# A change to a kernel

A Trainium2 kernel in Tile. Each change is traced through the code before it is run; then its result is given, and at the end why.

## The reference

~~~python
import math
import jax, jax.numpy as jnp
from jax import lax
import numpy as np
D_MODEL = 1024
BATCH = 1
SEQ = 512
DEPTH = 2
N_MIXERS = 2
N_HEADS = 4
QK_DIM = D_MODEL // (2 * N_HEADS)
V_DIM = D_MODEL // N_HEADS
CHUNK = 128
GATE_CAP = 15.0
CONV_WIDTH = 3
D_FF = 4 * D_MODEL
EPS = 1e-6
N_MLSTM_LAYERS = (DEPTH + 1) // 2
N_CONV_LAYERS = DEPTH // 2
QK_COLS = N_HEADS * QK_DIM
MLSTM_IN = 2 * QK_COLS + 2 * D_MODEL + 2 * N_HEADS
CONV_IN = 3 * D_MODEL
kernel_name = "hybrid_mlstm_shortconv_sqrelu"
def rms_norm(x, g):
    xf = x.astype(jnp.float32)
    y = xf * lax.rsqrt(jnp.mean(xf * xf, axis=-1, keepdims=True) + EPS)
    return (y * g.astype(jnp.float32)).astype(x.dtype)
def mlstm_mixer(x, w_in, b_gates, g_hnorm, w_out):
    B_, S, _ = x.shape
    nc = S // CHUNK
    proj = x @ w_in
    q, k, v, o, gates = jnp.split(
        proj, [QK_COLS, 2 * QK_COLS, 2 * QK_COLS + D_MODEL, 2 * QK_COLS + 2 * D_MODEL], axis=-1)
    f32 = jnp.float32
    q = q.astype(f32).reshape(B_, S, N_HEADS, QK_DIM).transpose(0, 2, 1, 3)
    k = (k.astype(f32) * (QK_DIM ** -0.5)).reshape(B_, S, N_HEADS, QK_DIM).transpose(0, 2, 1, 3)
    v = v.astype(f32).reshape(B_, S, N_HEADS, V_DIM).transpose(0, 2, 1, 3)
    gates = gates.astype(f32) + b_gates.astype(f32)
    gates = GATE_CAP * jnp.tanh(gates / GATE_CAP)
    ig = gates[..., :N_HEADS].transpose(0, 2, 1)
    logf = jax.nn.log_sigmoid(gates[..., N_HEADS:]).transpose(0, 2, 1)
    qc = q.reshape(B_, N_HEADS, nc, CHUNK, QK_DIM)
    kc = k.reshape(B_, N_HEADS, nc, CHUNK, QK_DIM)
    vc = v.reshape(B_, N_HEADS, nc, CHUNK, V_DIM)
    igc = ig.reshape(B_, N_HEADS, nc, CHUNK)
    bcum = jnp.cumsum(logf.reshape(B_, N_HEADS, nc, CHUNK), axis=-1)
    b_last = bcum[..., -1]
    log_w = b_last[..., None] - bcum + igc
    m_loc = jnp.max(log_w, axis=-1)
    w = jnp.exp(log_w - m_loc[..., None])
    kv_loc = jnp.einsum('bhcl,bhcld,bhcle->bhcde', w, kc, vc)
    n_loc = jnp.einsum('bhcl,bhcld->bhcd', w, kc)
    def step(carry, inp):
        C, n, m = carry
        bl, ml, kvl, nl = inp
        m_new = jnp.maximum(bl + m, ml)
        a = jnp.exp(bl + m - m_new)
        s = jnp.exp(ml - m_new)
        C_new = a[..., None, None] * C + s[..., None, None] * kvl
        n_new = a[..., None] * n + s[..., None] * nl
        return (C_new, n_new, m_new), (C, n, m)
    init = (jnp.zeros((B_, N_HEADS, QK_DIM, V_DIM), f32),
            jnp.zeros((B_, N_HEADS, QK_DIM), f32),
            jnp.zeros((B_, N_HEADS), f32))
    xs = (jnp.moveaxis(b_last, 2, 0), jnp.moveaxis(m_loc, 2, 0),
          jnp.moveaxis(kv_loc, 2, 0), jnp.moveaxis(n_loc, 2, 0))
    _, (C_prev, n_prev, m_prev) = lax.scan(step, init, xs)
    C_prev = jnp.moveaxis(C_prev, 0, 2)
    n_prev = jnp.moveaxis(n_prev, 0, 2)
    m_prev = jnp.moveaxis(m_prev, 0, 2)
    causal = jnp.tril(jnp.ones((CHUNK, CHUNK), dtype=bool))
    logD = bcum[..., :, None] - bcum[..., None, :] + igc[..., None, :]
    logD = jnp.where(causal, logD, -jnp.inf)
    log_inter = bcum + m_prev[..., None]
    m_t = jnp.maximum(jnp.max(logD, axis=-1), log_inter)
    Dm = jnp.exp(logD - m_t[..., None])
    scores = jnp.einsum('bhcld,bhcsd->bhcls', qc, kc) * Dm
    inter = jnp.exp(log_inter - m_t)
    num = (jnp.einsum('bhcls,bhcse->bhcle', scores, vc)
           + inter[..., None] * jnp.einsum('bhcld,bhcde->bhcle', qc, C_prev))
    den = jnp.sum(scores, axis=-1) + inter * jnp.einsum('bhcld,bhcd->bhcl', qc, n_prev)
    h = num / jnp.maximum(jnp.abs(den), jnp.exp(-m_t))[..., None]
    h = h.reshape(B_, N_HEADS, S, V_DIM).transpose(0, 2, 1, 3)
    h = h * lax.rsqrt(jnp.mean(h * h, axis=-1, keepdims=True) + EPS)
    h = h * g_hnorm.astype(f32).reshape(N_HEADS, V_DIM)
    h = jax.nn.sigmoid(o.astype(f32)) * h.reshape(B_, S, D_MODEL)
    return h.astype(x.dtype) @ w_out
def short_conv_mixer(x, w_in, w_conv, w_out):
    proj = x @ w_in
    bgate, cgate, xh = jnp.split(proj, 3, axis=-1)
    u = cgate * xh
    conv = lax.conv_general_dilated(
        u, w_conv[:, None, :].astype(u.dtype), window_strides=(1,),
        padding=[(CONV_WIDTH - 1, 0)],
        dimension_numbers=('NWC', 'WIO', 'NWC'),
        feature_group_count=D_MODEL)
    return (bgate * conv) @ w_out
def sqrelu_mlp(x, w_up, w_down):
    h = jax.nn.relu(x @ w_up)
    return (h * h) @ w_down
def setup_inputs(seed: int = 0) -> dict:
    key = jax.random.key(seed)
    ks = jax.random.split(key, 12)
    f32 = jnp.float32
    x = jax.random.normal(ks[0], (BATCH, SEQ, D_MODEL), f32)
    norm_g = 1.0 + 0.05 * jax.random.normal(ks[1], (DEPTH, 4, D_MODEL), f32)
    w_in_mlstm = jax.random.normal(ks[2], (N_MLSTM_LAYERS, D_MODEL, MLSTM_IN), f32) * D_MODEL ** -0.5
    i_bias = -3.0 + 0.1 * jax.random.normal(ks[3], (N_MLSTM_LAYERS, N_HEADS), f32)
    f_bias = (jnp.linspace(3.0, 6.0, N_HEADS, dtype=f32)[None, :]
              + 0.1 * jax.random.normal(ks[4], (N_MLSTM_LAYERS, N_HEADS), f32))
    b_gates_mlstm = jnp.concatenate([i_bias, f_bias], axis=-1)
    g_hnorm = 1.0 + 0.05 * jax.random.normal(ks[5], (N_MLSTM_LAYERS, D_MODEL), f32)
    w_out_mlstm = jax.random.normal(ks[6], (N_MLSTM_LAYERS, D_MODEL, D_MODEL), f32) * D_MODEL ** -0.5
    w_in_conv = jax.random.normal(ks[7], (N_CONV_LAYERS, D_MODEL, CONV_IN), f32) * D_MODEL ** -0.5
    w_conv = jax.random.normal(ks[8], (N_CONV_LAYERS, CONV_WIDTH, D_MODEL), f32) * CONV_WIDTH ** -0.5
    w_out_conv = jax.random.normal(ks[9], (N_CONV_LAYERS, D_MODEL, D_MODEL), f32) * D_MODEL ** -0.5
    w_mlp_up = jax.random.normal(ks[10], (DEPTH, D_MODEL, D_FF), f32) * D_MODEL ** -0.5
    w_mlp_down = jax.random.normal(ks[11], (DEPTH, D_FF, D_MODEL), f32) * D_FF ** -0.5
    return {"x": x, "norm_g": norm_g, "w_in_mlstm": w_in_mlstm, "b_gates_mlstm": b_gates_mlstm,
            "g_hnorm": g_hnorm, "w_out_mlstm": w_out_mlstm, "w_in_conv": w_in_conv,
            "w_conv": w_conv, "w_out_conv": w_out_conv, "w_mlp_up": w_mlp_up,
            "w_mlp_down": w_mlp_down}
def reference(x, norm_g, w_in_mlstm, b_gates_mlstm, g_hnorm, w_out_mlstm, w_in_conv,
              w_conv, w_out_conv, w_mlp_up, w_mlp_down):
    for i in range(DEPTH):
        g = norm_g[i]
        j = i // N_MIXERS
        h = rms_norm(x, g[0])
        if i % N_MIXERS == 0:
            h = mlstm_mixer(h, w_in_mlstm[j], b_gates_mlstm[j], g_hnorm[j], w_out_mlstm[j])
        else:
            h = short_conv_mixer(h, w_in_conv[j], w_conv[j], w_out_conv[j])
        x = x + rms_norm(h, g[1])
        h = sqrelu_mlp(rms_norm(x, g[2]), w_mlp_up[i], w_mlp_down[i])
        x = x + rms_norm(h, g[3])
    return x
_drawn_inputs = setup_inputs
def setup_inputs(seed=0):
    import zlib
    import numpy as np
    out = dict(_drawn_inputs(seed))
    spreads = {}
    factors = {}
    for name, (base, spread) in spreads.items():
        noise = np.random.default_rng([zlib.crc32(name.encode()), seed]).standard_normal(out[name].shape)
        drawn = base * np.exp(spread * noise) if base else spread * noise
        out[name] = __import__('jax').numpy.asarray(drawn.astype(out[name].dtype))
    for name, factor in factors.items():
        out[name] = (out[name] * factor).astype(out[name].dtype)
    return out
~~~

## The kernel

This version passes the check below. Parts that the changes do not touch are left out, as marked.

~~~python
from contextlib import ExitStack
import concourse.bass as bass
import concourse.tile as tile
from concourse import mybir
from concourse.masks import make_identity
from concourse._compat import with_exitstack
F32 = mybir.dt.float32
F32R = mybir.dt.float32r
BF16 = mybir.dt.bfloat16
AF = mybir.ActivationFunctionType
ALU = mybir.AluOpType
P = 128
D = 1024
S = 512
NT = S // P
KO = D // P
H = 4
DK = 128
DV = 256
VA = DV + 1
QK = H * DK
FF = 4 * D
G = 4
CAP = 15.0
EPS = 1e-6
NU = 15
NHB = 4
NRAW = 7
NT2 = 8
LATE = 10.4
BLOCK = 5.2
PROD = 2.86
AHEAD = 3
# ... lines 34 to 49 left out
):
    nc = tc.nc
    x2, out2 = x[0], out[0]
    const = ctx.enter_context(tc.tile_pool(name="const", bufs=1))
    big = ctx.enter_context(tc.tile_pool(name="big", bufs=1))
    ps = ctx.enter_context(tc.tile_pool(name="ps", bufs=1, space=bass.MemoryType.PSUM))
    dram = ctx.enter_context(tc.tile_pool(name="dram", bufs=1, space=bass.MemoryType.DRAM))
    def psum(tag, bufs):
        return ps.tile([P, 512], F32, tag=tag, name=tag, bufs=bufs)
    def pu():
        return psum("pu", 4)
    def pd():
        return psum("pd", 2)
    def pt():
        return psum("pt", 2)
    def half_kb(dtype=F32, n=512):
        return big.tile([P, n], dtype, tag="t2", name="t2", bufs=NT2)
    def split(dst_hi, dst_lo, src):
        hi = nc.scalar.copy(dst_hi, src)
        lo = nc.vector.tensor_tensor(
            out=dst_lo, in0=src, in1=dst_hi.bitcast(F32), op=ALU.subtract
        )
        return hi.ins, lo.ins
    def unit(shape, dtype=F32):
        return big.tile([P] + shape, dtype, tag="u", name="u", bufs=NU)
    def pair(dtype=F32R):
        return big.tile([P, 2, 2, 2, 256], dtype, tag="hb", name="hb", bufs=NHB)
    def raw_tile(shape, dtype=F32):
        return big.tile([P] + shape, dtype, tag="raw", name="raw", bufs=NRAW)
    def load(src, a):
        raw = raw_tile([1024])
        nc.sync.dma_start(raw.rearrange("p (a b) -> p a b", a=a), src)
        return raw
    def piece(src, a):
        return halved(load(src, a), a)
    def halved(raw, a):
        w = unit([2, 1024], F32R)
        split(w[:, 0, :], w[:, 1, :], raw)
        return w.rearrange("p s (a b) -> p s a b", a=a)
    def cols_piece(wm, c0):
        return piece(wm[:, c0 : c0 + P].rearrange("(ko p) m -> p ko m", p=P), KO)
    def mm3(o, lhs, rhs, first, last):
        lh, ll = lhs
        rh, rl = rhs
        nc.tensor.matmul(o, lh, rh, start=first, stop=False, skip_group_check=True)
        nc.tensor.matmul(o, lh, rl, start=False, stop=False, skip_group_check=True)
        nc.tensor.matmul(o, ll, rh, start=False, stop=last, skip_group_check=True)
    def rows_of(hT, k, t):
        c = (t % 2) * P
        return [hT[k // 2][:, i, t // 2, k % 2, c : c + P] for i in range(2)]
    def proj_T(o, w, xT, t0, t1):
        for ko in range(KO):
            if ko % 2 == 0:
                step(BLOCK * (t1 - t0) / NT / 4)
            mm3(
                o[:, t0 * P : t1 * P],
                (w[:, 0, ko, :], w[:, 1, ko, :]),
                [xT.f[i][ko // 4][:, ko % 4, t0 * P : t1 * P] for i in range(2)],
                ko == 0,
                ko == KO - 1,
            )
    queue = []
    def put_off(us, fn):
        queue.append([us, fn])
    def step(us):
        for item in queue:
            item[0] -= us
        while queue and queue[0][0] <= 0:
            queue.pop(0)[1]()
    def flush(n=0):
        while len(queue) > n:
            queue.pop(0)[1]()
    ident = const.tile([P, P], F32, name="ident")
    make_identity(nc, ident)
    mhalf = const.tile([P, 2], F32, name="mhalf")
    nc.vector.memset(mhalf, -0.5)
    def gain(i, k):
        g = const.tile([P, D], F32, tag="gain", name="gain", bufs=2)
        nc.gpsimd.dma_start(g, norm_g[i, k].partition_broadcast(P))
        return g
    def small(n=1):
        return const.tile([P, n], F32, tag="small", name="small", bufs=16)
    def rstd_of(ms, n=2):
        r = small()
        nc.vector.scalar_tensor_tensor(
            out=r, in0=ms[:, 0:1], scalar=EPS, in1=ms[:, 1:2], op0=ALU.add, op1=ALU.add
        )
        for i in range(2, n):
            nc.vector.tensor_tensor(out=r, in0=r, in1=ms[:, i : i + 1], op=ALU.add)
        nc.gpsimd.tensor_tensor(out=r, in0=r, in1=mhalf[:, 0:1], op=ALU.pow)
        return r
    def junk(n):
        return big.tile([P, n], BF16, tag="junk", name="junk", bufs=1)
    def part_ms(src, ms, i):
        n = src.shape[-1]
        nc.scalar.activation(
            junk(n), src, AF.Square, scale=float(D) ** -0.5, accum_out=ms[:, i : i + 1]
        )
    class Plain:
        def __init__(self):
            self.f = [[unit([4, S], F32R) for _ in range(2)] for _ in range(2)]
        def take(self, t, q, tp):
            c = slice(t * P, (t + 1) * P)
            return split(
                self.f[0][q][:, :, c], self.f[1][q][:, :, c], tp.rearrange("p (k n) -> p k n", k=4)
            )
    class Seven:
        def __init__(self):
            self.f = {}
            self.keep = [None, None]
            self.first = None
        def part(self, name, c, src):
            if name not in self.f:
                self.f[name] = unit([2, 4, 256], F32R)
            f = self.f[name]
            split(f[:, 0, :, c], f[:, 1, :, c], src)
        def take(self, t, q, tp):
            c = slice((t % 2) * P, (t % 2 + 1) * P)
            a = tp.rearrange("p (k n) -> p k n", k=4)
            if t < 2:
                if t == 0:
                    self.keep[q] = raw_tile([4, 256])
                self.part(("a11", "a12")[q], c, a)
                nc.scalar.copy(self.keep[q][:, :, c], a)
                return
            if q == 0:
                self.first = a
                return
            tt = nc.vector.tensor_tensor
            k0, k1 = (k[:, :, c] for k in self.keep)
            def temp():
                return half_kb().rearrange("p (k n) -> p k n", k=4)
            p1, r3 = temp(), temp()
            self.part("a22", c, a)
            nc.scalar.copy(p1, a)
            tt(out=p1, in0=self.first, in1=p1, op=ALU.subtract)
            tt(out=r3, in0=self.first, in1=k0, op=ALU.subtract)
            self.part("p1", c, p1)
            tt(out=k0, in0=k0, in1=p1, op=ALU.subtract)
            self.part("n2", c, k0)
            self.part("r3", c, r3)
            tt(out=k1, in0=k1, in1=k0, op=ALU.subtract)
            self.part("p4", c, k1)
    def halves(n=2):
        return [slice(i * D // n, (i + 1) * D // n) for i in range(n)]
    def pre_norm(t, xt, g, xT, late):
        ms = small(2)
        for hf, hs in enumerate(halves()):
            part_ms(xt[:, hs], ms, hf)
        r = rstd_of(ms)
        xns = []
        for hs, gh in zip(halves(), g if isinstance(g, list) else [g[:, hs] for hs in halves()]):
            xn = half_kb()
            ins = nc.vector.scalar_tensor_tensor(
# ... lines 204 to 206 left out
        def turn():
            for q, xn in enumerate(xns):
                tp = pt()
                for k in range(4):
                    nc.tensor.transpose(
                        tp[:, k * P : (k + 1) * P], xn[:, k * P : (k + 1) * P], ident
                    )
                last = xT.take(t, q, tp)
            return last
        if late is None:
            return ins.ins, turn
        put_off(late, turn)
    def add_normed(yg, ms, xt, store):
        r = rstd_of(ms, len(yg))
        for hs, y in yg:
            nc.vector.scalar_tensor_tensor(
                out=xt[:, hs], in0=y, scalar=r, in1=xt[:, hs], op0=ALU.mult, op1=ALU.add
            )
            if store is not None:
                nc.sync.dma_start(store[:, hs], xt[:, hs])
    def last_product(wm, r0, hT, g, tail, accs=None, ends=False, ahead=None):
        flush()
        ws = {}
# ... lines 230 to 234 left out
        def ks(o, t, cs, k0, k1):
            hf, c0 = divmod(cs.start, 512)
            n = cs.stop - cs.start
            for k in range(k0, k1):
                w = ws[hf][k // 2]
                mm3(
                    o[:, 0:n],
                    rows_of(hT, k, t),
                    (w[:, 0, k % 2, c0 : c0 + n], w[:, 1, k % 2, c0 : c0 + n]),
                    k == 0,
                    k == KO - 1,
                )
        def done(o, t, cs):
            n = cs.stop - cs.start
            step(BLOCK * n / 512)
            i = len(ygs[t])
            if i == 0:
                mss[t] = small(len(parts[t]))
            yg = half_kb(n=n) if accs is None else accs[t][:, cs]
            ygs[t].append((cs, yg))
            last = i == len(parts[t]) - 1
            o = o[:, 0:n]
            if accs is None:
                part_ms(o, mss[t], i)
                nc.vector.tensor_tensor(out=yg, in0=o, in1=g[:, cs], op=ALU.mult)
            else:
                y = accs[t][:, cs]
                nc.vector.tensor_tensor(out=y, in0=y, in1=o, op=ALU.add)
                part_ms(y, mss[t], i)
                eng = nc.vector if ends and t == NT - 1 else nc.gpsimd
                eng.tensor_tensor(out=yg, in0=y, in1=g[:, cs], op=ALU.mult)
            if last:
                tail(t, ygs[t], mss[t])
        for hf in range(2):
            ws[hf] = [
                piece(
                    wm[r0 + 2 * i * P : r0 + 2 * (i + 1) * P, halves()[hf]].rearrange(
                        "(k p) m -> p k m", p=P
                    ),
# ... lines 274 to 276 left out
            ]
            os = [pd() for _ in range(2)]
            first = KO - 2 if hf == 0 else 0
            for t in range(2):
                ks(os[t], t, parts[t][hf], 0, first)
            for t in range(2):
                ks(os[t], t, parts[t][hf], first, KO)
                done(os[t], t, parts[t][hf])
        for t in range(2, NT):
            if ahead is not None:
                ahead()
            for cs in parts[t]:
                o = pd()
                ks(o, t, cs, 0, KO)
                done(o, t, cs)
    wi = w_in_mlstm[0]
    xT = Plain()
    def token_tiles():
        ts = [unit([2, D]) for _ in range(NT // 2)]
        return [ts[t // 2][:, t % 2, :] for t in range(NT)]
    xs = token_tiles()
    def load_x(t):
        nc.sync.dma_start(xs[t], x2[t * P : (t + 1) * P, :])
    v = [None] * NT
    def v_src(hf, i):
        c0 = 2 * QK + hf * 512
        return wi[2 * i * P : 2 * (i + 1) * P, c0 : c0 + 512].rearrange("(k p) m -> p k m", p=P)
    def v_half(hf, ws, before, after):
        for t in range(NT):
            before(t)
            o = pu()
            for ko in range(KO):
                if ko % 2 == 0:
                    step(BLOCK / 4)
                mm3(
                    o,
                    [xT.f[i][ko // 4][:, ko % 4, t * P : (t + 1) * P] for i in range(2)],
                    (ws[ko // 2][:, 0, ko % 2, :], ws[ko // 2][:, 1, ko % 2, :]),
                    ko == 0,
                    ko == KO - 1,
                )
            if hf == 0:
                if t % 2 == 0:
                    v[t : t + 2] = [unit([2, H, VA])] * 2
                v[t] = v[t][:, t % 2]
                nc.gpsimd.memset(v[t][:, :, DV : DV + 1], 1.0)
            nc.scalar.copy(
                v[t][:, 2 * hf : 2 * hf + 2, 0:DV], o.rearrange("p (h e) -> p h e", h=2)
            )
            after(t)
    grow = const.tile([1, D], F32, tag="gain", name="grow", bufs=2)
    nc.sync.dma_start(grow, norm_g[0, 0].rearrange("(one n) -> one n", one=1))
    for hs in halves():
        nc.sync.dma_start(xs[0][:, hs], x2[0:P, hs])
    raws = [load(v_src(0, i), 2) for i in range(2)]
    load_x(1)
    raws += [load(v_src(0, i), 2) for i in range(2, 4)]
    ones = const.tile([1, P], F32, name="ones")
    nc.vector.memset(ones, 1.0)
    g0 = const.tile([P, D], F32, tag="gain", name="gain", bufs=2)
    gps = [pu() for _ in range(2)]
    for hs, o in zip(halves(), gps):
        nc.tensor.matmul(o, ones, grow[:, hs], start=True, stop=True)
    normed, turn = pre_norm(0, xs[0], gps, xT, None)
    with tc.issue_after(normed):
        ws = [halved(raws[0], 2)]
    hi, lo = turn()
    def next_x(t):
        if t + 1 < NT:
            if t > 0:
                load_x(t + 1)
            pre_norm(t + 1, xs[t + 1], g0, xT, 2.6)
    with tc.issue_after(hi), tc.issue_after(lo):
        ws.append(halved(raws[1], 2))
        for hs, o in zip(halves(), gps):
            nc.scalar.copy(g0[:, hs], o)
        next_x(0)
        ws += [halved(raw, 2) for raw in raws[2:]]
    v_half(0, ws, lambda t: next_x(t) if t > 0 else None, lambda t: None)
    graw = raw_tile([KO, 2 * H])
    later = tc.keep_in_program_order
    later(
        nc.sync.dma_start(
            graw,
            wi[:, 2 * QK + 2 * D : 2 * QK + 2 * D + 2 * H].rearrange("(ko p) m -> p ko m", p=P),
        )
    )
    gw = raw_tile([KO, P], F32R)
    nc.gpsimd.memset(gw.bitcast(F32), 0.0)
    for e in range(2):
        split(
# ... lines 368 to 371 left out
    bg = const.tile([P, 1], F32, name="bg")
    nc.gpsimd.memset(bg, 0.0)
    bcol = b_gates[0].rearrange("(n one) -> n one", one=1)
    later(nc.sync.dma_start(bg[0:H, :], bcol[0:H]))
    later(nc.sync.dma_start(bg[32 : 32 + H, :], bcol[H : 2 * H]))
    bgc = const.tile([P, 1], F32, name="bgc")
    later(
        nc.vector.tensor_scalar(out=bgc, in0=bg, scalar1=1.0 / CAP, scalar2=None, op0=ALU.mult)
    )
# ... lines 381 to 384 left out
    for ko in range(KO):
        for part in range(2):
            nc.tensor.matmul(
                gp,
                gw[:, ko, :],
                xT.f[part][ko // 4][:, ko % 4, :],
                start=ko == 0 and part == 0,
                stop=ko == KO - 1 and part == 1,
            )
    def take_qk(i, o):
        h = i // 2
        if i % 2 == 0:
            if h % 2 == 0:
                qk[h : h + 2] = [pair(F32).rearrange("p a b c n -> p a (b c n)")] * 2
            qk[h] = qk[h][:, h % 2, :].rearrange("p (a n) -> p a n", a=2)
            nc.scalar.mul(qk[h][:, 1, :], o, float(DK) ** -0.5)
            kT[h] = qk[h][:, 1, :]
        else:
            nc.vector.tensor_copy(qk[h][:, 0, :], o)
            qT[h] = qk[h][:, 0, :]
    qkw = []
    def qk_blocks(i0, i1):
        for i in range(i0, i1):
            while len(qkw) < min(2 * H, i + 3):
                h, q = len(qkw) // 2, len(qkw) % 2
                qkw.append(cols_piece(wi, (0 if q else QK) + h * DK))
            o = pu()
            proj_T(o, qkw[i], xT, 0, NT)
            take_qk(i, o)
# ... lines 414 to 416 left out
    def rows():
        i = row_i[0]
        row_i[0] += 1
        return row_tiles[i // 4][0:H, i % 4, :]
    GR = 32 + H
# ... lines 422 to 444 left out
    M = rows()
    mprev = const.tile([H, NT + 1], F32, name="mprev")
# ... lines 447 to 456 left out
    def by_chunk(r):
        return r.rearrange("h (c l) -> h c l", l=P)
# ... lines 459 to 477 left out
    acol = const.tile([P, NT, H], F32, name="acol")
    nc.scalar.copy(acol, cp4[:, :, 0, 0:H])
    ecol = const.tile([P, NT, 3, H], F32, name="ecol")
# ... lines 481 to 486 left out
    dec = const.tile([P, NT, H], F32, name="dec")
    nc.vector.tensor_copy(dec.rearrange("p c h -> p (c h)"), dps[:, 0 : NT * H])
    M2 = big.tile([P, S], F32R, tag="t2", name="M2", bufs=NT2)[0:GR, :]
    nc.gpsimd.memset(M2.bitcast(F32), 0.0)
    split(M2[0:H, :], M2[32:GR, :], M)
    sel = big.tile([P, H, P], F32R, tag="t2", name="sel", bufs=NT2)[0:GR, :, :]
# ... lines 493 to 499 left out
    DT = pair(F32).rearrange("p a b c (d l) -> p (a b) (c d) l", l=P)
# ... lines 501 to 526 left out
    C = [None] * H
    Cs = unit([2, H, VA])
    def chunk_of(ts, c):
        if c % 2 == 0:
            ts[c : c + 2] = [raw_tile([2, S])] * 2
        ts[c] = ts[c][:, c % 2, :]
        return ts[c].rearrange("p (h l) -> p h l", h=H)
    def scores(c):
        cs = slice(c * P, (c + 1) * P)
        sp = pd()
        for h in range(H):
            nc.tensor.matmul(
                sp[:, h * P : (h + 1) * P], kT[h][:, cs], qT[h][:, cs], start=True, stop=True
            )
        nc.vector.tensor_tensor(
            out=chunk_of(Pm, c),
            in0=sp.rearrange("p (h l) -> p h l", h=H),
            in1=DT[:, :, c, :],
            op=ALU.mult,
        )
        if c < NT - 1:
            kp = pd()
            for h in range(H):
                nc.tensor.transpose(kp[:, h * P : (h + 1) * P], kT[h][:, cs], ident)
            nc.vector.tensor_tensor(
                out=chunk_of(kw, c),
                in0=kp.rearrange("p (h l) -> p h l", h=H),
                in1=ecol[:, c, 2, :].unsqueeze(2).broadcast_to([P, H, P]),
                op=ALU.mult,
            )
    def core(c, hf):
# ... lines 558 to 562 left out
        for h in range(2 * hf, 2 * hf + 2):
            ip = pt()
            nc.tensor.matmul(
                ip[:, 0:VA], Pm[c][:, h * P : (h + 1) * P], v[c][:, h, :], start=True, stop=True
            )
            if c == 0:
                nc.scalar.copy(comb[c][:, h, :], ip[:, 0:VA])
            else:
                ep = pd()
                nc.tensor.matmul(ep[:, 0:VA], qT[h][:, cs], C[h], start=True, stop=True)
                nc.scalar.mul(comb[c][:, h, :], ep[:, 0:VA], ecol[:, c, 0, h : h + 1])
                nc.vector.tensor_tensor(
                    out=comb[c][:, h, :], in0=comb[c][:, h, :], in1=ip[:, 0:VA], op=ALU.add
                )
            if c < NT - 1:
                vp = pd()
                nc.tensor.matmul(
                    vp[:, 0:VA], kw[c][:, h * P : (h + 1) * P], v[c][:, h, :], start=True, stop=True
                )
                Cn = Cs[:, c % 2, h, :]
                if c == 0:
                    nc.vector.tensor_copy(Cn, vp[:, 0:VA])
                else:
                    nc.vector.scalar_tensor_tensor(
                        out=Cn,
# ... lines 588 to 590 left out
                        op0=ALU.mult,
                        op1=ALU.add,
                    )
                C[h] = Cn
# ... lines 595 to 610 left out
        nc.vector.tensor_tensor(out=f, in0=f, in1=ms, op=ALU.mult)
        nc.vector.tensor_scalar(out=f, in0=f, scalar1=EPS, scalar2=None, op0=ALU.add)
        nc.gpsimd.tensor_tensor(out=f, in0=f, in1=mhalf, op=ALU.pow)
        nc.vector.tensor_tensor(out=f, in0=f, in1=r, op=ALU.mult)
        for i in range(2):
# ... lines 616 to 619 left out
    vrow = half_kb(n=P)[0:32, :]
    nc.sync.dma_start(vrow[0:24, :], w_conv[0].rearrange("k (j p) -> (k j) p", p=P))
    nc.sync.dma_start(vrow[24:32, :], g_hnorm[0].rearrange("(j p) -> j p", p=P))
    vps = pt()
    nc.tensor.transpose(vps[:, 0:32], vrow, ident[0:32, 0:32])
    vcol = const.tile([P, 32], F32, name="vcol")
    nc.vector.tensor_copy(vcol, vps[:, 0:32])
    hT = [None] * (KO // 2)
    def put_pair(ts, j, src):
        if j % 2 == 0:
            ts[j // 2] = pair()
        f = ts[j // 2]
        split(f[:, 0, :, j % 2, :], f[:, 1, :, j % 2, :], src.rearrange("p (a n) -> p a n", a=2))
    def take_o(j, o, late):
        sg = half_kb()
        nc.scalar.activation(sg, o, AF.Sigmoid)
        put_off(late, lambda: gated(j, sg))
    def gated(j, sg):
        h, e0 = j // 2, (j % 2) * P
        tp = pt()
        for c in range(NT):
            nc.tensor.transpose(tp[:, c * P : (c + 1) * P], comb[c][:, h, e0 : e0 + P], ident)
        pr = half_kb()
        nc.vector.scalar_tensor_tensor(
            out=pr, in0=tp, scalar=vcol[:, 24 + j : 25 + j], in1=sg, op0=ALU.mult, op1=ALU.mult
        )
        put_pair(hT, j, pr)
    def scores_and_core(t):
        scores(t)
        if t > 0:
            core(t - 1, 0)
    v_half(1, [piece(v_src(1, i), 2) for i in range(4)], lambda t: None, scores_and_core)
    for j in range(KO):
        w = cols_piece(wi, 2 * QK + D + j * P)
        o = pu()
        proj_T(o, w, xT, 0, NT)
        take_o(j, o, BLOCK if j < KO - 1 else 0)
        if j <= NT:
            core((j - 1) % NT, 0 if j == 0 else 1)
    xs = token_tiles()
    xd = [dram.tile([P, D], F32, name=f"xd{t}") for t in range(NT)]
    def fetch_x():
        xs[:] = token_tiles()
        for t in range(NT):
            nc.gpsimd.dma_start(xs[t], xd[t])
    def tail_to(gn, nxt):
        def tail(t, yg, ms2):
            if nxt is None:
                add_normed(yg, ms2, xs[t], out2[t * P : (t + 1) * P, :])
            else:
                add_normed(yg, ms2, xs[t], None)
                pre_norm(t, xs[t], gn, nxt, LATE)
                nc.gpsimd.dma_start(xd[t], xs[t])
        return tail
    for t in range(NT):
        load_x(t)
    xT2 = Seven()
    def prod(o, fw, fx, first):
        for p in range(4):
            step(PROD / 4)
            for u in range(2):
                mm3(
                    o[:, u * 256 : (u + 1) * 256],
                    [fw[:, i, p, u * P : (u + 1) * P] for i in range(2)],
                    [fx[:, i, p, :] for i in range(2)],
                    first and p == 0 and u == 0,
                    p == 3,
                )
    class Quad:
        def __init__(self, wm, c0, c1, xT, take, claim=lambda: None):
            self.wm, self.cols, self.xT, self.take = wm, (c0, c1), xT, take
            self.claim = claim
        def block(self, kh, nh):
            c = self.cols[nh]
            raw = raw_tile([4, 256])
            nc.sync.dma_start(
                raw,
                self.wm[kh * 512 : (kh + 1) * 512, c : c + 256].rearrange("(p q) m -> q p m", q=P),
            )
            return raw
        def factor(self, src):
            w = unit([2, 4, 256], F32R)
            split(w[:, 0], w[:, 1], src)
            return w
        def values(self):
            return by_tile(half_kb())
        def prepare(self):
            self.f1 = self.factor(self.block(0, 0))
        def prepare_more(self):
            self.f2 = self.factor(self.block(1, 0))
        def begin(self, bank):
            self.x, self.y = bank(), pu()
            prod(self.x, self.f1, self.xT.f["a11"], True)
            nc.scalar.mul(by_tile(self.y), by_tile(self.x), -1.0)
        def second(self):
            prod(self.x, self.f2, self.xT.f["a12"], False)
        def put_by(self):
            self.v = self.values()
            nc.scalar.copy(self.v, by_tile(self.x))
        def sums(self):
            tt = nc.vector.tensor_tensor
            a, b = self.block(0, 0), self.block(0, 1)
            tt(out=a, in0=a, in1=b, op=ALU.add)
            d = self.block(1, 1)
            t2 = raw_tile([4, 256])
            tt(out=t2, in0=a, in1=d, op=ALU.add)
            tt(out=b, in0=b, in1=d, op=ALU.add)
            c = self.block(1, 0)
            tt(out=c, in0=c, in1=t2, op=ALU.add)
            self.ts = c, a, t2, b, d
        def run_first(self):
            tt = nc.vector.tensor_tensor
            f = self.xT.f
            self.claim()
            o, z, y = pd(), pd(), self.y
            f4, f5, f6, f7, f3 = (self.factor(t) for t in self.ts)
            prod(o, f4, f["a22"], True)
            prod(z, f5, f["p1"], True)
            s5 = self.values()
            nc.scalar.copy(s5, by_tile(z))
            prod(y, f6, f["n2"], False)
            s2 = self.values()
            nc.scalar.copy(s2, by_tile(y))
            prod(z, f3, f["p4"], False)
            prod(y, f7, f["r3"], False)
            tt(out=s2, in0=by_tile(z), in1=s2, op=ALU.add)
            self.take(1, 0, s2, None)
            s3 = self.values()
            nc.scalar.mul(s3, by_tile(y), -1.0)
            tt(out=s5, in0=by_tile(y), in1=s5, op=ALU.add)
            self.take(1, 1, s5, None)
            self.take(0, 0, self.v, None)
            tt(out=s3, in0=by_tile(o), in1=s3, op=ALU.add)
            self.take(0, 1, s3, None)
        def run(self, begun):
            tt = nc.vector.tensor_tensor
            f = self.xT.f
            bank = pd if begun else pu
            self.claim()
            a, b = self.block(0, 0), self.block(0, 1)
            if not begun:
                self.f1 = self.factor(a)
                self.begin(pu)
            y = self.y
            tt(out=a, in0=a, in1=b, op=ALU.add)
            f5 = self.factor(a)
            z = bank()
            if not begun:
                prod(z, f5, f["p1"], True)
            d = self.block(1, 1)
            tt(out=a, in0=a, in1=d, op=ALU.add)
            f6 = self.factor(a)
            prod(y, f6, f["n2"], False)
            s5, s2 = self.values(), self.values()
            if begun:
                nc.scalar.copy(s2, by_tile(y))
                prod(z, f5, f["p1"], True)
            nc.scalar.copy(s5, by_tile(z))
            if not begun:
                nc.scalar.copy(s2, by_tile(y))
            c = self.block(1, 0)
            if not begun:
                self.f2 = self.factor(c)
                self.second()
                self.take(0, 0, self.values(), by_tile(self.x))
            tt(out=b, in0=b, in1=d, op=ALU.add)
            prod(y, self.factor(b), f["r3"], False)
            o = bank()
            nc.scalar.mul(by_tile(o), by_tile(y), -1.0)
            prod(z, self.factor(d), f["p4"], False)
            tt(out=s5, in0=by_tile(y), in1=s5, op=ALU.add)
            self.take(1, 1, s5, None)
            tt(out=s2, in0=by_tile(z), in1=s2, op=ALU.add)
            self.take(1, 0, s2, None)
            if begun:
                self.take(0, 0, self.v, None)
            tt(out=a, in0=a, in1=c, op=ALU.add)
            prod(o, self.factor(a), f["a22"], False)
            self.take(0, 1, self.values(), by_tile(o))
    def enter(quads):
        for qd in quads:
            qd.prepare()
        yield
        for qd in quads:
            qd.prepare_more()
        quads[0].sums()
        yield
        flush(2)
        for qd, bank in zip(quads, (pd, pd, pu)):
            qd.begin(bank)
        for qd in quads:
            qd.second()
            qd.put_by()
        flush()
    def by_tile(o):
        return o.rearrange("p (u n) -> p u n", u=2)
    def mlp(i, xT, gain_of, tail_of, ends=False, ahead=None):
        NG = FF // P // G
        hs = [None] * (FF // P // 2)
        def quad(g):
            def take(nh, half, c, o):
                j = 2 * g + nh
                if o is not None:
                    nc.scalar.activation(c, o, AF.Relu)
                else:
                    o = c
                nc.vector.scalar_tensor_tensor(
                    out=c, in0=o, scalar=0.0, in1=c, op0=ALU.max, op1=ALU.mult
                )
                if hs[j] is None:
                    hs[j] = pair()
                split(hs[j][:, 0, half], hs[j][:, 1, half], c)
            return Quad(w_up[i], g * 512, g * 512 + 256, xT, take)
        ys = []
        def down(g):
            if g == 0:
                ys.extend(token_tiles())
            for hf, cs in enumerate(halves()):
                ws = [
                    piece(
                        w_dn[i][r * P : (r + 2) * P, cs].rearrange("(k p) m -> p k m", p=P), 2
                    )
                    for r in (g * G, g * G + 2)
                ]
                for t in range(NT):
                    o = pd()
                    for k in range(G):
                        w = ws[k // 2]
                        mm3(
                            o,
                            rows_of(hs, g * G + k, t),
                            (w[:, 0, k % 2, :], w[:, 1, k % 2, :]),
                            k == 0,
                            k == G - 1,
                        )
                    yh = ys[t][:, cs]
                    if g == 0:
                        nc.scalar.copy(yh, o)
                    else:
                        nc.vector.tensor_tensor(out=yh, in0=yh, in1=o, op=ALU.add)
        quads = [quad(g) for g in range(NG)]
        yield from enter(quads[:AHEAD])
        gy, tail = gain_of(), tail_of()
        quads[0].run_first()
        quads[1].run(True)
        for g in range(NG - 2):
            down(g)
            quads[g + 2].run(g + 2 < AHEAD)
            if g == NG - 4:
                fetch_x()
        last_product(w_dn[i], FF - D, hs[-(KO // 2) :], gy, tail, ys, ends, ahead)
    def conv(xT, gain_of, tail_of, ahead):
        wm = w_in_conv[0]
        yT = [None] * (KO // 2)
        ys = {}
        tt = nc.vector.tensor_tensor
        def gated(p):
            u = raw_tile([2, S])
            uh = u.rearrange("p u (h n) -> p h u n", h=2)
            got = {}
            def claim():
                if p % 2 == 0:
                    ys[0] = unit([4, S])
                    nc.gpsimd.memset(ys[0][:, 0, 0:1], 0.0)
                nc.gpsimd.memset(u[:, 0, 0:1], 0.0)
            def take(nh, half, v, o):
                if (nh, half) == (0, 0) and o is not None:
                    nc.scalar.copy(v, o)
                    o = None
                got[nh, half] = v if o is None else o
                if (0, half) in got and (1, half) in got:
                    tt(out=uh[:, half], in0=got[0, half], in1=got[1, half], op=ALU.mult)
                if len(got) < 4:
                    return
                for i in range(2):
                    j = 2 * p + i
                    y = ys[0][:, j % 4, :]
                    nc.scalar.mul(y, u[:, i, :], vcol[:, 16 + j : 17 + j])
                    for k in (1, 0):
                        n = 2 - k
                        nc.vector.scalar_tensor_tensor(
                            out=y[:, n:],
                            in0=u[:, i, : S - n],
                            scalar=vcol[:, 8 * k + j : 8 * k + j + 1],
                            in1=y[:, n:],
                            op0=ALU.mult,
                            op1=ALU.add,
                        )
            return Quad(wm, D + p * 256, 2 * D + p * 256, xT, take, claim)
        def out_gate(b):
            def take(nh, half, v, o):
                j = 2 * b + nh
                y = ys[0].rearrange("p u (h n) -> p h u n", h=2)[:, half, 2 * nh : 2 * nh + 2, :]
                tt(out=v, in0=v if o is None else o, in1=y, op=ALU.mult)
                if yT[j] is None:
                    yT[j] = pair()
                split(yT[j][:, 0, half], yT[j][:, 1, half], v)
            return Quad(wm, b * 512, b * 512 + 256, xT, take)
        quads = [gated(0), gated(1), gated(2), out_gate(0), gated(3), out_gate(1)]
        first = quads[:AHEAD]
        yield from enter(first)
        quads[0].run_first()
        for i in (1, 3, 2, 4, 5):
            quads[i].run(quads[i] in first)
            if i == 2:
                fetch_x()
        last_product(w_out_conv[0], 0, yT, gain_of(), tail_of(), ahead=ahead)
    xT3, xT4 = Seven(), Seven()
    m0 = mlp(
        0, xT2, lambda: gain(0, 3), lambda: tail_to(gain(1, 0), xT3), ahead=lambda: next(sc)
    )
    sc = conv(xT3, lambda: gain(1, 1), lambda: tail_to(gain(1, 2), xT4), lambda: next(m1))
    m1 = mlp(1, xT4, lambda: gain(1, 3), lambda: tail_to(None, None), ends=True)
    last_product(
        w_out_mlstm[0], 0, hT, gain(0, 1), tail_to(gain(0, 2), xT2), ahead=lambda: next(m0)
    )
    for m in (m0, sc, m1):
        for _ in m:
            pass
_INS = [
    "x", "norm_g", "w_in_mlstm", "b_gates_mlstm", "g_hnorm", "w_out_mlstm", "w_in_conv",
    "w_conv", "w_out_conv", "w_mlp_up", "w_mlp_down",
]
_OUTS = [((1, 512, 1024), "float32")]
def kernel(**inputs):
    import numpy as _np
    import concourse.bacc as _bacc
    import concourse.tile as _tile
    from concourse import mybir as _mybir
    from concourse.bass_utils import run_bass_kernel_spmd as _run
    nc = _bacc.Bacc("TRN2", target_bir_lowering=False, num_devices=1)
    arrays, args = {}, []
    for name in _INS:
        a = _np.ascontiguousarray(inputs[name])
        arrays[f"in_{name}_dram"] = a
        args.append(nc.dram_tensor(f"in_{name}_dram", a.shape, _mybir.dt.from_np(a.dtype), kind="ExternalInput").ap())
    for i, (shape, dtype) in enumerate(_OUTS):
        dt = _mybir.dt.from_np(_np.dtype(dtype))
        args.append(nc.dram_tensor(f"out_{i}_dram", shape, dt, kind="ExternalOutput").ap())
    with _tile.TileContext(nc) as tc:
        tile_hybrid_trunk(tc, *args)
    r = _run(nc, [arrays], core_ids=[0])
    got = tuple(r.results[0][f"out_{i}_dram"] for i in range(len(_OUTS)))
    return got[0]
~~~

## The check

Each version is built for the chip and then run in the instruction-level simulator with its race detector on. The run must end, and the outputs must be finite and agree with the reference within bounds. A version can fail by a data race, a semaphore race, a deadlock, NaN or inf, wrong values, a read of memory that it has not written, or a refusal by the build. The simulator fills memory that was never written with NaN and refuses most reads of bytes that still belong to an earlier tile. Tile gives a tile its slot at its first write; tiles of one tag take their slots in the order in which the code first writes them, while other ready work may be reordered; a deadlock over slots is found when the kernel is built.

## Change 1, to the kernel above

~~~diff
--- before.py
+++ after.py
@@ -289,6 +289,27 @@
                 o = pd()
                 ks(o, t, cs, 0, KO)
                 done(o, t, cs)
+    class Sums:
+        def __init__(self, wm, c0, c1):
+            def src(kh, c):
+                return wm[kh * 512 : (kh + 1) * 512, c : c + 256].rearrange("(p q) m -> q p m", q=P)
+            self.a, self.b, self.c, self.d = src(0, c0), src(0, c1), src(1, c0), src(1, c1)
+            self.f = [
+                dram.tile([P, 4, 256], F32, name=f"f{n}_{len(made)}") for n in (5, 6, 7, 3)
+            ]
+        def stage(self, i):
+            f5, f6, f7, f3 = self.f
+            if i == 0:
+                for f, blk in zip(self.f, (self.a, self.d, self.b, self.c)):
+                    nc.sync.dma_start(f, blk)
+                return
+            for f, blk in (((f5, self.b), (f7, self.d)), ((f6, f5),), ((f3, f6),))[i - 1]:
+                nc.gpsimd.dma_start(f, blk, accum_op=ALU.add, max_dma_last_dim=D)
+    made = {}
+    def sums_of(key, wm, cols):
+        for c in cols:
+            made[key, c[0]] = Sums(wm, *c)
+        return [made[key, c[0]] for c in cols]
     wi = w_in_mlstm[0]
     xT = Plain()
     def token_tiles():
@@ -644,7 +665,23 @@
             out=pr, in0=tp, scalar=vcol[:, 24 + j : 25 + j], in1=sg, op0=ALU.mult, op1=ALU.mult
         )
         put_pair(hT, j, pr)
+    def up_cols(gs):
+        return [(g * 512, g * 512 + 256) for g in gs]
+    early = sums_of(0, w_up[0], up_cols(range(AHEAD)))
+    later = sums_of(
+        "conv",
+        w_in_conv[0],
+        [(D + p * 256, 2 * D + p * 256) for p in range(3)]
+        + up_cols([0])
+        + [(D + 768, 2 * D + 768)]
+        + up_cols([1]),
+    ) + sums_of(1, w_up[1], up_cols(range(AHEAD)))
+    def all_of(sums, i):
+        for sm in sums:
+            sm.stage(i)
     def scores_and_core(t):
+        if t != 2:
+            all_of(early, min(t, 2))
         scores(t)
         if t > 0:
             core(t - 1, 0)
@@ -654,6 +691,8 @@
         o = pu()
         proj_T(o, w, xT, 0, NT)
         take_o(j, o, BLOCK if j < KO - 1 else 0)
+        if j == 3:
+            all_of(early, 3)
         if j <= NT:
             core((j - 1) % NT, 0 if j == 0 else 1)
     xs = token_tiles()
@@ -686,9 +725,10 @@
                     p == 3,
                 )
     class Quad:
-        def __init__(self, wm, c0, c1, xT, take, claim=lambda: None):
+        def __init__(self, wm, c0, c1, xT, take, key, claim=lambda: None):
             self.wm, self.cols, self.xT, self.take = wm, (c0, c1), xT, take
             self.claim = claim
+            self.pre = made.get((key, c0))
         def block(self, kh, nh):
             c = self.cols[nh]
             raw = raw_tile([4, 256])
@@ -716,24 +756,17 @@
         def put_by(self):
             self.v = self.values()
             nc.scalar.copy(self.v, by_tile(self.x))
-        def sums(self):
-            tt = nc.vector.tensor_tensor
-            a, b = self.block(0, 0), self.block(0, 1)
-            tt(out=a, in0=a, in1=b, op=ALU.add)
-            d = self.block(1, 1)
-            t2 = raw_tile([4, 256])
-            tt(out=t2, in0=a, in1=d, op=ALU.add)
-            tt(out=b, in0=b, in1=d, op=ALU.add)
-            c = self.block(1, 0)
-            tt(out=c, in0=c, in1=t2, op=ALU.add)
-            self.ts = c, a, t2, b, d
+        def summed(self, i):
+            raw = raw_tile([4, 256])
+            nc.sync.dma_start(raw, self.pre.f[i])
+            return self.factor(raw)
         def run_first(self):
             tt = nc.vector.tensor_tensor
             f = self.xT.f
             self.claim()
             o, z, y = pd(), pd(), self.y
-            f4, f5, f6, f7, f3 = (self.factor(t) for t in self.ts)
-            prod(o, f4, f["a22"], True)
+            prod(o, self.factor(self.block(1, 1)), f["a22"], True)
+            f5, f6, f7, f3 = (self.summed(i) for i in range(4))
             prod(z, f5, f["p1"], True)
             s5 = self.values()
             nc.scalar.copy(s5, by_tile(z))
@@ -755,20 +788,24 @@
             tt = nc.vector.tensor_tensor
             f = self.xT.f
             bank = pd if begun else pu
+            pre = self.pre is not None
             self.claim()
-            a, b = self.block(0, 0), self.block(0, 1)
+            if not pre:
+                a, b = self.block(0, 0), self.block(0, 1)
             if not begun:
-                self.f1 = self.factor(a)
+                self.f1 = self.factor(self.block(0, 0) if pre else a)
                 self.begin(pu)
             y = self.y
-            tt(out=a, in0=a, in1=b, op=ALU.add)
-            f5 = self.factor(a)
+            if not pre:
+                tt(out=a, in0=a, in1=b, op=ALU.add)
+            f5 = self.summed(0) if pre else self.factor(a)
             z = bank()
             if not begun:
                 prod(z, f5, f["p1"], True)
-            d = self.block(1, 1)
-            tt(out=a, in0=a, in1=d, op=ALU.add)
-            f6 = self.factor(a)
+            if not pre:
+                d = self.block(1, 1)
+                tt(out=a, in0=a, in1=d, op=ALU.add)
+            f6 = self.summed(1) if pre else self.factor(a)
             prod(y, f6, f["n2"], False)
             s5, s2 = self.values(), self.values()
             if begun:
@@ -777,24 +814,27 @@
             nc.scalar.copy(s5, by_tile(z))
             if not begun:
                 nc.scalar.copy(s2, by_tile(y))
-            c = self.block(1, 0)
+            if not pre or not begun:
+                c = self.block(1, 0)
             if not begun:
                 self.f2 = self.factor(c)
                 self.second()
                 self.take(0, 0, self.values(), by_tile(self.x))
-            tt(out=b, in0=b, in1=d, op=ALU.add)
-            prod(y, self.factor(b), f["r3"], False)
+            if not pre:
+                tt(out=b, in0=b, in1=d, op=ALU.add)
+            prod(y, self.summed(2) if pre else self.factor(b), f["r3"], False)
             o = bank()
             nc.scalar.mul(by_tile(o), by_tile(y), -1.0)
-            prod(z, self.factor(d), f["p4"], False)
+            prod(z, self.factor(self.block(1, 1) if pre else d), f["p4"], False)
             tt(out=s5, in0=by_tile(y), in1=s5, op=ALU.add)
             self.take(1, 1, s5, None)
             tt(out=s2, in0=by_tile(z), in1=s2, op=ALU.add)
             self.take(1, 0, s2, None)
             if begun:
                 self.take(0, 0, self.v, None)
-            tt(out=a, in0=a, in1=c, op=ALU.add)
-            prod(o, self.factor(a), f["a22"], False)
+            if not pre:
+                tt(out=a, in0=a, in1=c, op=ALU.add)
+            prod(o, self.summed(3) if pre else self.factor(a), f["a22"], False)
             self.take(0, 1, self.values(), by_tile(o))
     def enter(quads):
         for qd in quads:
@@ -802,7 +842,6 @@
         yield
         for qd in quads:
             qd.prepare_more()
-        quads[0].sums()
         yield
         flush(2)
         for qd, bank in zip(quads, (pd, pd, pu)):
@@ -829,7 +868,7 @@
                 if hs[j] is None:
                     hs[j] = pair()
                 split(hs[j][:, 0, half], hs[j][:, 1, half], c)
-            return Quad(w_up[i], g * 512, g * 512 + 256, xT, take)
+            return Quad(w_up[i], g * 512, g * 512 + 256, xT, take, i)
         ys = []
         def down(g):
             if g == 0:
@@ -863,6 +902,10 @@
         quads[0].run_first()
         quads[1].run(True)
         for g in range(NG - 2):
+            if i == 0:
+                for k in range(3):
+                    if 0 <= g - k < 4:
+                        all_of(later[3 * k : 3 * k + 3], g - k)
             down(g)
             quads[g + 2].run(g + 2 < AHEAD)
             if g == NG - 4:
@@ -905,7 +948,7 @@
                             op0=ALU.mult,
                             op1=ALU.add,
                         )
-            return Quad(wm, D + p * 256, 2 * D + p * 256, xT, take, claim)
+            return Quad(wm, D + p * 256, 2 * D + p * 256, xT, take, "conv", claim)
         def out_gate(b):
             def take(nh, half, v, o):
                 j = 2 * b + nh
@@ -914,7 +957,7 @@
                 if yT[j] is None:
                     yT[j] = pair()
                 split(yT[j][:, 0, half], yT[j][:, 1, half], v)
-            return Quad(wm, b * 512, b * 512 + 256, xT, take)
+            return Quad(wm, b * 512, b * 512 + 256, xT, take, "conv")
         quads = [gated(0), gated(1), gated(2), out_gate(0), gated(3), out_gate(1)]
         first = quads[:AHEAD]
         yield from enter(first)
~~~

### Trace

1. Hunks in order.
- `Sums`: four DRAM tiles [128,4,256] fp32 per quad. `stage(0)` copies a, d, b, c into them on SP. Stages 1 to 3 are accumulating DMAs on GpSimd.
- `early` holds 3 Sums and `later` is rebound to 9 Sums. `scores_and_core` stages `early` at t=0,1,3.
- `j == 3` runs stage 3 of `early`.
- `Quad` gains `key` and `self.pre`.
- `sums()` is replaced by `summed(i)`, a load into a "raw" slot and then a "u" slot. `run_first` gets a new factor assignment.
- `run` gets `pre` branches.
- `enter` drops `quads[0].sums()`.
- The mlp Quad gets key `i`. The mlp 0 loop stages `later`.
- The conv Quads get key "conv".

2. Names. `later = tc.keep_in_program_order` is called for `graw`, `bg` and `bgc`, all before the rebinding, which sits after `gated`. No printed line calls `later(...)` afterwards. The left-out parts of `core` are traced after the rebinding, but they are not visible and are not relied on. In `made[key, c[0]] = Sums(wm, *c)`, `len(made)` is read before the insert and runs 0..11, so the 48 DRAM tile names differ. Each tile is 128·1024·4 = 512 KiB, 24 MiB in total.

3. Contents of the staged tiles. Write a = block(0,0), b = block(0,1), c = block(1,0), d = block(1,1). The constructor `src(0, c0), src(0, c1), src(1, c0), src(1, c1)` has the same meaning.
- Stage 0: `zip(self.f, (self.a, self.d, self.b, self.c))` gives f5=a, f6=d, f7=b, f3=c.
- Stage 1: f5=a+b and f7=b+d.
- Stage 2: f6=d+f5=a+b+d.
- Stage 3: f3=c+f6=a+b+c+d.

So `summed(0..3)` = a+b, a+b+d, b+d, a+b+c+d.

4. Stage order. For `early`, t=0 gives stage 0, t=1 gives stage 1, t=2 is skipped, t=3 gives `min(3,2)`=2, and j=3 gives stage 3. All of these are traced before the first `last_product`, and so before any `summed`. For `later`, NG = 4096/128/4 = 8 and g runs 0..5. Group k gets stage g−k, so k=0 runs at g=0..3, k=1 at g=1..4 and k=2 at g=2..5. All three groups reach stage 3 inside mlp 0. Their first read is in conv's `run_first`, traced in the final `for m in (m0, sc, m1)` after m0 is exhausted. Every tile is fully written before its first read.

5. Key lookup. The conv columns listed are (D+256p, 2D+256p) for p=0..2, then (0,256), (D+768, 2D+768) and (512,768). They match `gated(0..3)` with c0 = 1024, 1280, 1536, 1792 and `out_gate(0,1)` with c0 = 0, 512. All six conv quads have `pre`. In each mlp, quads 0..2 have `pre` and quads 3..7 get None and take the old path. `run_first` is called only on quads[0], which always has `pre`.

6. Are the accumulating DMAs legal and ordered? The Trainium skill, page "DMA: Bandwidth & Descriptors", ties accumulate to the GpSimd queue, and `nc.gpsimd.dma_start` is used. Each destination element is named once. The same page warns that an accumulate beside another access of the same bytes loses writes, and that one queue does not order two DMAs. The stage 0 write, the accumulate and the `summed` read are accesses to one tracked DRAM pool tile, so Tile places completion waits between them. The same holds for stage 2, whose source is f5. On `max_dma_last_dim=D` the Trainium skill does not say anything. The verdict does not rest on it.

7. `run` with `pre`, compared with the old lines. Old f5 = a+b is paired with p1, and new `summed(0)` = a+b matches. Old f6 = a+b+d is paired with n2, and `summed(1)` matches. Old b+d is paired with r3, and `summed(2)` matches. Old d is paired with p4, and `block(1, 1)` matches. Old a+b+d+c is paired with a22, and `summed(3)` matches. When not begun (conv quads 3, 4, 5), `f1` comes from `block(0, 0)`, and `c` is loaded under `not pre or not begun` before `self.f2 = self.factor(c)`. When begun, `a`, `b`, `c` and `d` are never referenced. The PSUM sequence and start flags are unchanged, so `run` computes the same values.

8. Old `run_first`. `sums()` ended with `self.ts = c, a, t2, b, d`, where c = c+t2 = a+b+c+d, a = a+b, t2 = a+b+d, b = b+d and d = d. These unpack as `f4, f5, f6, f7, f3`. Hence f4 = a+b+c+d multiplies `f["a22"]` and f3 = d multiplies `f["p4"]`. This is the same pairing as in `run`.

9. New `run_first`. `prod(o, self.factor(self.block(1, 1)), f["a22"], True)` multiplies a22 by d. `f5, f6, f7, f3 = (self.summed(i) for i in range(4))` makes f3 = a+b+c+d, and the unchanged `prod(z, f3, f["p4"], False)` multiplies p4 by it. The two weights are exchanged. Do the exchanged products cancel somewhere? `o` feeds only `tt(out=s3, in0=by_tile(o), in1=s3, op=ALU.add)` and `take(0, 1, ...)`. `z` after p4 feeds only `s2` and `take(1, 0, ...)`. They reach different outputs, so nothing cancels.

10. Check by algebra. Let X11, X12 be the two K halves of tokens 0..255 and X21, X22 those of tokens 256..511. From `Seven`: p1 = X21−X22, r3 = X21−X11, n2 = X11−X21+X22, p4 = X12−n2.
- y starts at −X11·a.
- y then adds n2(a+b+d), which is s2.
- y then adds r3(b+d), giving y = −X21·a + X22(a+b+d).
- The old s3 = −y + X22(a+b+c+d) = X21·a + X22·c, which is the correct block.
- The new s3 = −y + X22·d = X21·a − X22(a+b), which is wrong by X22(a+b+c).
- `take(1, 0)` is wrong by p4(a+b+c).

Both errors are sums over 512 terms of unit-size activations times weights of scale D^-0.5, as large as the true values or larger. They enter 256 of the 4096 hidden columns of both MLPs for half the tokens each, and the cgate and xh columns of `gated(0)`. Every value stays finite.

11. Slots. The old path held five "raw" tiles from `enter` until `run_first`, plus t2 among them. The new path holds one raw at a time, and each is released after its `split`. For "u", the old code made five factors before the first `prod`. The new code makes one, consumes it, then makes four, so the peak is no higher. In `run` with `pre`, fewer raws are live. The removed `sums()` carried only Tile-generated waits on its own tiles. A slot deadlock is not indicated. SBUF and PSUM tags and sizes are unchanged.

12. Queue neighbours. For data, the accumulates on GpSimd wait only for SP copies or earlier accumulates whose sources are input weights. `summed` loads on SP wait for those accumulates, which are traced much earlier and need no SBUF slot. No cycle forms.

13. Weighing. Staging order, keys, ordering and `run` all close. A builder refusal of the DRAM-to-DRAM accumulate or its keyword is possible, but no printed line supports it. The exchange of d and a+b+c+d in `run_first` is certain on every schedule and hits three stages of the network. The forecast is a run that ends with finite outputs outside the bounds.

Verdict before the run: it gives wrong values (chance of passing: 3 in 100).

### Result

The version gave wrong values.

~~~text
output 0 (1, 512, 1024): relative error 6.402e-01 (under 2e-2 is asked for); farthest at (0, 77, 877): -2.5187323093414307 for 6.113796234130859
~~~

## Trying a fix

Step 9's exchange in `run_first` is the fault. The relative error 6.402e-01 against 2e-2 fits step 10's two wrong blocks, and token 77 at (0, 77, 877) lies in the half served by `take(1, 0)`. The a22 product needs `summed(3)`; the p4 product needs `block(1, 1)`.

~~~diff
--- before.py
+++ after.py
@@ -766,6 +766,7 @@
             self.claim()
             o, z, y = pd(), pd(), self.y
-            prod(o, self.factor(self.block(1, 1)), f["a22"], True)
-            f5, f6, f7, f3 = (self.summed(i) for i in range(4))
+            prod(o, self.summed(3), f["a22"], True)
+            f5, f6, f7 = (self.summed(i) for i in range(3))
+            f3 = self.factor(self.block(1, 1))
             prod(z, f5, f["p1"], True)
             s5 = self.values()
~~~

With a+b+c+d on a22 and d on p4, `run_first` computes the same products as before the change and as `run` does. The count stays at five raw loads and five factors, one before the first product and four after it, so no slot is added. `summed(3)` is now read first, but stage 3 of every group is traced earlier. The failing run already reached the comparison, so only a second numerical slip hidden by this one remains as a risk, and it is small. Chance of passing: 95 in 100.

The patched version passed the check.

The pass confirms the exchange in `run_first` as the fault, and no second numerical slip was hidden behind it at the check's bounds. The patch cures it: the two weights are back at their products, while the staged sums, the accumulating DMAs and the `pre` branches all stay. It adds no order and gives up no part of the change, and the printed code shows no other place to mend. The patched version was not run on a chip.

## Why change 1 failed

The rule comes from the reference's matrix product: each product of the seven-product scheme needs its own pair of activation factor and weight sum. Before the change, the order of `self.ts = c, a, t2, b, d` against the unpacking in `run_first` protected that pairing. An exchange is wrong arithmetic on every schedule, so a chip would give wrong values too (not run).

The trace in hindsight. Steps 8 to 10 decided it, and the algebra of step 10 recomputes. The count in step 10, "256 of the 4096 hidden columns of both MLPs for half the tokens each", holds for each of the two errors by itself. Together they touch the quad's 512 columns: columns 0..255 are wrong for tokens 256..511 and columns 256..511 for tokens 0..255. Step 11's "one raw at a time" is only the order of the code: with `NRAW = 7` slots, a later load may land before an earlier tile is split, which adds no need for slots. Step 12 is false in one clause, "whose sources are input weights": the stage 3 accumulate waits for the stage 2 accumulate, whose result it adds from the staged tile `f6`, and stage 2 itself reads the staged `f5`; neither source is an input weight. Its conclusion that no cycle forms still holds.

Step 6 rested on unprinted builder behaviour, the tracking of DRAM tiles, and left `max_dma_last_dim=D` open. Step 2 left open a `later(...)` call in the left-out part of `core`. The patched version keeps those lines and passed, so these doubts close for the build and the simulator; the accumulating DMAs were not run on a chip.

To carry over. When sums of weight blocks in a Strassen-style product are precomputed elsewhere and fetched by index, write out what each stored tile holds and match it against the activation factor of every product in each path that uses it. A reused name such as `f3` can mean different sums in two places.
